# A change to a kernel

A Trainium2 kernel in Tile. Each change is traced through the code before it is run; then its result is given, and at the end why.

## The inputs

From the reference program:

~~~python
D_MODEL = 1024
BATCH = 1
SEQ = 1024
DEPTH = 1
D_FF = 2816
HEAD_DIM = 64
NSA_HEADS = 8
NSA_KV_GROUPS = 2
NSA_HPG = NSA_HEADS // NSA_KV_GROUPS
CMP_BLOCK = 32
CMP_STRIDE = 16
CMP_HIDDEN = 256
SEL_BLOCK = 64
SEL_TOP_N = 16
SEL_Q_BLOCK = 64
WINDOW = 512
WIN_Q_BLOCK = 128
FOX_HEADS = 8
FOX_Q_BLOCK = 128
MEM_LEN = 256
MEM_HEADS = 4
MEM_HEAD_DIM = D_MODEL // MEM_HEADS
NUM_BUCKETS = 32
MAX_DISTANCE = 128
RMS_EPS = 1e-6
NEG_INF = -1e30
FORCE_BONUS = 1e4
NSA_Q = NSA_HEADS * HEAD_DIM
NSA_KV = NSA_KV_GROUPS * HEAD_DIM
FOX_W = FOX_HEADS * HEAD_DIM
IN_SPLITS = (NSA_Q, NSA_KV, NSA_KV, NSA_KV, NSA_KV, NSA_KV, NSA_KV, 3 * NSA_HEADS,
             FOX_W, FOX_W, FOX_W, FOX_HEADS, D_MODEL, D_MODEL)
IN_WIDTH = NSA_Q + 6 * NSA_KV + 3 * NSA_HEADS + 3 * FOX_W + FOX_HEADS + 2 * D_MODEL
kernel_name = 'hybrid_nsa_fox_macaron'
~~~

The reference program's inputs, by name, type and shape:

~~~text
x: float32 [1, 1024, 1024]
mem: float32 [1, 256, 1024]
rel_bias_table: float32 [32, 8]
ffn1_norm: float32 [1, 1024]
ffn1_w_gate: float32 [1, 1024, 2816]
ffn1_w_up: float32 [1, 1024, 2816]
ffn1_w_down: float32 [1, 2816, 1024]
mix_norm: float32 [1, 1024]
mix_w_in: float32 [1, 1024, 4896]
mix_b_forget: float32 [1, 8]
cmp_pos_k: float32 [1, 32, 64]
cmp_pos_v: float32 [1, 32, 64]
cmp_k_w1: float32 [1, 2048, 256]
cmp_k_w2: float32 [1, 256, 64]
cmp_v_w1: float32 [1, 2048, 256]
cmp_v_w2: float32 [1, 256, 64]
w_up_nsa: float32 [1, 512, 1024]
w_up_fox: float32 [1, 512, 1024]
mix_w_out: float32 [1, 1024, 1024]
mem_q_norm: float32 [1, 1024]
mem_kv_norm: float32 [1, 1024]
mem_w_q: float32 [1, 1024, 1024]
mem_w_kv: float32 [1, 1024, 2048]
mem_w_o: float32 [1, 1024, 1024]
ffn2_norm: float32 [1, 1024]
ffn2_w_gate: float32 [1, 1024, 2816]
ffn2_w_up: float32 [1, 1024, 2816]
ffn2_w_down: float32 [1, 2816, 1024]
final_norm: float32 [1024]
~~~

## The kernel

This version passes the check below. Parts that the changes do not touch are left out, as marked.

~~~python
import math
from contextlib import ExitStack
import numpy as np
import concourse.bass as bass
import concourse.tile as tile
from concourse import mybir
from concourse.masks import make_identity
F32 = mybir.dt.float32
F32R = mybir.dt.float32r
BF16 = mybir.dt.bfloat16
AF = mybir.ActivationFunctionType
ALU = mybir.AluOpType
# ... lines 13 to 15 left out
P = 128
S = 1024
D = 1024
NT = S // P
KC = D // P
# ... lines 21 to 25 left out
_OFF = dict(qn=0, kc=512, vc=640, ks=768, vs=896, kw=1024, vw=1152, g=1280, qf=1304, kf=1816,
            vf=2328, f=2840, ga=2848, gb=3872)
VW = 288
RVL = 384
def _pack(a):
    units, index = [], {}
    def add(key, u):
        u = u.reshape(P, -1)
        if u.shape[1] < 1024:
            u = np.concatenate([u, np.zeros((P, 1024 - u.shape[1]), np.float32)], 1)
        index[key] = len(units)
        units.append(u)
    def col(key, w, c0, n=P):
        add(key, w[:, c0:c0 + n].reshape(-1, P, n).transpose(1, 0, 2))
    def ffn(n):
        for c in range(NFF):
            col(("g" + n, c), a[f"ffn{n}_w_gate"][0], c * P)
            col(("u" + n, c), a[f"ffn{n}_w_up"][0], c * P)
            add(("d" + n, c), a[f"ffn{n}_w_down"][0][c * P:(c + 1) * P])
    kv = a["mem_w_kv"][0]
    for c in range(8):
        col(("mk", c), kv, c * P)
    for ch in range(2):
        for j in range(4):
            add(("mv", ch, j), kv[j * 256:(j + 1) * 256, D + ch * 512:D + ch * 512 + 512]
                .reshape(2, P, 512).transpose(1, 0, 2))
    ffn("1")
    w = a["mix_w_in"][0]
    for n in ("kc", "vc", "ks", "kw"):
        col((n, 0), w, _OFF[n])
# ... lines 56 to 64 stand in the diff
    for n in ("k", "v"):
        for j in range(4):
            add(("c" + n, j), a[f"cmp_{n}_w1"][0][j * 512:(j + 1) * 512].reshape(4, P, 256).transpose(1, 0, 2))
    for n, k in (("ua", "w_up_nsa"), ("ub", "w_up_fox")):
        for c in range(4):
            add((n, c), a[k][0][:, c * 256:(c + 1) * 256].reshape(4, P, 2, P).transpose(1, 2, 0, 3))
    for n, k in (("wo", "mix_w_out"), ("mo", "mem_w_o")):
        for b in range(2):
            for ch in range(2):
                for j in range(2):
                    add((n, b, ch, j), a[k][0].reshape(2, 2, 2, P, D)[j, :, b, :, ch * 512:ch * 512 + 512].transpose(1, 0, 2))
    for c in range(8):
        col(("mq", c), a["mem_w_q"][0], c * P)
    ffn("2")
    return units, index
# ... lines 80 to 94 left out
def _arrays(inputs):
# ... lines 96 to 98 left out
    arrays = {
        "x": a["x"][0].reshape(NT, P, D),
        "mem": a["mem"][0].reshape(2, P, D),
        "w": np.stack(units),
        "gains": np.stack([a[n].reshape(D) for n in _NORMS]),
        "gmem": a["mem_kv_norm"].reshape(KC, P).T,
        "tbl": a["rel_bias_table"],
        "bf": a["mix_b_forget"].reshape(1, 8),
        "pos": np.stack([a["cmp_pos_" + n][0].reshape(16, P).T for n in "kv"]),
        "w2": np.stack([a[f"cmp_{n}_w2"][0].reshape(2, P, 64).transpose(1, 0, 2) for n in "kv"]),
# ... lines 109 to 121 left out
class Op:
    def __init__(self, on, run, after, uses, rank, delay, table):
        self.on, self.run, self.after, self.uses = on, run, after, uses
# ... lines 125 to 127 left out
        for a in after:
            a.heirs.append(self)
        for u in uses:
            u.users += 1
class Plan:
# ... lines 133 to 139 left out
    def op(self, on, run, reads=(), writes=(), rank=0.0, delay=0.0, table=None, hold=()):
        after, uses = {}, {}
        acc = [(x, False) for x in reads] + [(x, True) for x in writes]
        acc = [(x if isinstance(x, tuple) else (x, None), w) for x, w in acc]
        for (b, key), w in acc:
# ... lines 145 to 152 left out
        o = Op(on, run, list(after.values()), list(uses.values()), rank, delay, table)
        for (b, key), w in acc:
            if w:
                b.log = [e for e in b.log if key is not None and e[0] != key]
            b.log.append((key, o, w))
        self.ops.append(o)
# ... lines 159 to 178 left out
    def order(self, eps=60.0):
# ... lines 180 to 183 left out
        while len(done) < len(self.ops):
# ... lines 185 to 188 left out
            for o in ready:
# ... lines 190 to 192 left out
                for e in o.on:
# ... lines 194 to 196 left out
                    starts.append((t, o.rank, e, o))
# ... lines 198 to 206 left out
            for u in o.uses:
                pool, cap = self.caps[u.tag]
                if not u.open:
                    u.open, u.since = True, t
                    u.slot = self.pools[pool].pop(0)[1]
                    cap.pop(0)
                u.users -= 1
                u.until = max(u.until, o.end + 200.0)
                if not u.users:
                    for f in (self.pools[pool], cap):
                        f.append((u.until, u.slot))
# ... lines 218 to 225 left out
        return sorted(done, key=lambda o: o.start)
# ... lines 227 to 241 left out
class Halves:
# ... lines 243 to 248 left out
    def bufs(self, hf, k):
        return [self.t[hf][s][k // 2] for s in range(2)]
    def at(self, hf, k, a=0, b=512):
        return [self.t[hf][s][k // 2]()[:, (k % 2) * 512 + a:(k % 2) * 512 + b] for s in range(2)]
class Forms:
# ... lines 254 to 260 left out
    def bufs(self, i, k):
        return [self.t[i][s][k // 2] for s in range(2)]
    def at(self, i, k):
        return [self.t[i][s][k // 2]()[:, (k % 2) * 512:(k % 2) * 512 + 512] for s in range(2)]
class Block:
# ... lines 266 to 284 left out
    def buf(self, tag, dtype=F32):
        pool = TAGS[tag][0]
        n = {"u": 1024, "h": 512, "ps": 512, "sm": 8}[pool]
        return Buf(tag, lambda slot: self.pools[pool].tile([P, n], dtype, name=tag, tag=f"{pool}{slot}", bufs=1))
    def dram(self, shape, name):
        t = self.dr.tile(shape, F32, name=name)
        return Buf(None, lambda _: t)
# ... lines 292 to 298 left out
    def pe(self, ns, run, reads, writes):
        self.plan.op({"PE": ns}, lambda _: run(), reads, writes, self.r)
        self.r += ns * self.rate / 1000
    def act(self, n, run, reads, writes, count=1, sbuf=False, acc=False, table=None, rank=None, hold=()):
        ns = 0.833 * n + 53 * count + sbuf * 40 + 93 * acc
        self.plan.op({"ACT": ns}, lambda _: run(), reads, writes, self.r if rank is None else rank, table=table,
                     hold=hold)
    def dve(self, ns, run, reads, writes, rank=None, delay=0.0):
        self.plan.op({"DVE": ns}, lambda _: run(), reads, writes, self.r if rank is None else rank, delay)
    def pool(self, ns, run, reads, writes, rank=None):
        self.plan.op({"POOL": ns}, lambda _: run(), reads, writes, self.r if rank is None else rank)
    def dma(self, nbytes, run, reads, writes, rank=None):
        self.plan.op({"SP": max(60.0, nbytes / 350.0)}, lambda _: run(), reads, writes,
                     self.r if rank is None else rank, 2000.0)
    def mm3(self, out, a, b, first, last, more=False):
        mm = self.nc.tensor.matmul
        mm(out, a[0], b[0], start=first, stop=False, skip_group_check=more)
        mm(out, a[0], b[1], start=False, stop=False, skip_group_check=more)
        mm(out, a[1], b[0], start=False, stop=last, skip_group_check=more)
    def tr(self, out, src):
        k = src.shape[0]
        self.nc.tensor.transpose(out, src, self.ident[0:k, 0:k])
    def split(self, n, src, hi, lo, reads, wh, wl, scale=None, count=1, rank=None, sbuf=False):
        nc = self.nc
        sc = scale if callable(scale) else lambda: scale
        def f():
            for s, h in zip(src(), hi()):
                if scale is None:
                    nc.scalar.copy(h, s)
                else:
                    nc.scalar.activation(h, s, AF.Copy, scale=sc())
        def g():
            for s, h, l in zip(src(), hi(), lo()):
                if scale is None:
                    nc.vector.tensor_sub(l, s, h.bitcast(F32))
                else:
                    nc.vector.scalar_tensor_tensor(l, s, sc(), h.bitcast(F32), op0=ALU.mult, op1=ALU.subtract)
        self.act(n, f, reads, wh, count=count, rank=rank, sbuf=sbuf, hold=[b[0] if isinstance(b, tuple) else b for b in wl])
        self.dve(1.04 * n + 70 * count, g, list(reads) + list(wh), wl, rank=rank)
    def weight(self, key, lead=14.0, parts=1):
        nc = self.nc
        r = self.r - lead
        if key in self.kept:
            parts = [self.buf("w", F32R) for _ in range(2)]
            for b, d in zip(parts, self.kept[key]):
                self.dma(524288, lambda b=b, d=d: nc.sync.dma_start(b().bitcast(F32), d()), [d], [b], r)
            return parts
        raw, hi, lo = self.buf("wr"), self.buf("w", F32R), self.buf("w", F32R)
        if parts > 1:
            n = 1024 // parts
            for j in range(parts):
                cut = lambda b, j=j: [b()[:, j * n:j * n + n]]
                self.dma(4 * P * n, lambda c=cut, j=j: nc.sync.dma_start(c(raw)[0], self.io["w"][self.index[key]][:, j * n:j * n + n]),
                         [], [(raw, j)], r + 2 * j)
                self.split(n, lambda c=cut: c(raw), lambda c=cut: c(hi), lambda c=cut: c(lo), [(raw, j)], [(hi, j)], [(lo, j)],
                           rank=r + 4, sbuf=True)
            return hi, lo
        self.dma(524288, lambda: nc.sync.dma_start(raw(), self.io["w"][self.index[key]]), [], [raw], r)
        self.act(1024, lambda: nc.scalar.copy(hi(), raw()), [raw], [hi], sbuf=True, rank=r + 4, hold=[lo])
        self.dve(1135, lambda: nc.vector.tensor_sub(lo(), raw(), hi().bitcast(F32)), [raw, hi], [lo], rank=r + 4)
        return hi, lo
    def ahead_of(self, keys, r0, r1):
        r = self.r
        for n, key in enumerate(keys):
# ... lines 363 to 367 left out
    def gain(self, name, lead=20.0):
# ... lines 369 to 373 left out
    def wake(self, n):
        ps = self.buf("T4")
        def run():
            for _ in range(n):
                self.tr(ps()[:, 0:P], self.ident)
# ... lines 379 to 383 left out
        key = lambda j: j if parts > 1 else None
# ... lines 385 to 398 left out
    def norm_T(self, x, g, put, writes, key):
        xn = self.buf("xn")
        self.rms(x, g, xn, slack=1000.0)
        for j in range(2):
            ps = self.buf("T")
            def tr(ps=ps, j=j):
                for q in range(4):
                    self.tr(ps()[:, q * P:(q + 1) * P], xn()[:, (4 * j + q) * P:(4 * j + q + 1) * P])
# ... lines 407 to 411 left out
    def norm_into(self, x, g, H, t):
        hf, off = t // 4, (t % 4) * P
        put = lambda s, k: H.t[hf][s][k // 2]().rearrange("p (k t) -> p k t", k=2)[:, :, off:off + P]
        self.norm_T(x, g, put, lambda s, j: H.t[hf][s][2 * j:2 * j + 2], t % 4)
    def proj(self, key, hT, evac, lead=14.0):
        w = self.weight(key, lead)
        for hf in range(2):
            ps = self.buf("mm")
            for k in range(KC):
                def run(hf=hf, k=k, ps=ps):
                    self.mm3(ps(), [z()[:, k * P:(k + 1) * P] for z in w], hT.at(hf, k), k == 0, k == KC - 1)
                self.pe(681, run, list(w) + hT.bufs(hf, k), [ps])
            evac(hf, ps)
# ... lines 425 to 429 left out
    def left_sums(self, key0, key1, lead=12.0):
        nc = self.nc
        raw = [self.buf("wa") for _ in range(2)]
        for b, key in zip(raw, (key0, key1)):
# ... lines 434 to 451 left out
    def seven(self, key0, key1, F, use, apart=False):
# ... lines 453 to 455 left out
        vt = self.buf("vt")
        v, d = lambda: vt()[:, 0:512], lambda: vt()[:, 512:1024]
        def product(i, bank, first):
            w = make(i)
            for k in range(4):
                def run(k=k):
                    self.mm3(bank(), [w()[:, s * 512 + k * P:s * 512 + (k + 1) * P] for s in range(2)], F.at(i, k),
                             first and k == 0, k == 3, not first)
# ... lines 464 to 486 left out
    def norm_forms(self, x, g, F, t):
        nc, off, half = self.nc, (t % 4) * P, t // 4
# ... lines 489 to 491 left out
        for j in range(2):
            ps = self.buf("T4")
            def tr(ps=ps, j=j):
                for q in range(4):
                    self.tr(ps()[:, q * P:(q + 1) * P], xn()[:, (4 * j + q) * P:(4 * j + q + 1) * P])
# ... lines 497 to 504 left out
        part = lambda ij: F.raw[4 * ij[1] + t % 4]()[:, ij[0] * 512:ij[0] * 512 + 512]
# ... lines 506 to 522 left out
    def mix_pairs(self, F, pairs, ahead, between=lambda n: None):
        nc = self.nc
        def maker(keys):
# ... lines 526 to 532 left out
            def use(i, j, view, reads):
                d, gate = dst[i], keys[i][0] in ("ga", "gb")
# ... lines 535 to 552 left out
    def plain(self, F):
        hT = Halves(self, "h", F)
# ... lines 555 to 562 left out
    def load_rows(self, name, e, lead=8.0, rank=None):
# ... lines 564 to 574 left out
    def load_q(self, name, Q, hi_at, lead=14.0):
# ... lines 576 to 584 left out
    def ffn_up(self, n, F, between={}):
        nc, H = self.nc, NFF // 2
        gd = {i: self.dram([H, P, 512], f"gd{n}_{i}") for i in self.LEFT}
        def parts(c):
            sg = [self.buf("sg") for _ in range(2)]
            at = lambda i, j, sg=sg: sg[i]()[:, j * 512:j * 512 + 512]
            def gate(i, j, view, reads, sg=sg, at=at):
                self.act(512, lambda: nc.scalar.activation(at(i, j), view(), AF.Silu), reads, [(sg[i], j)], table="silu")
# ... lines 593 to 601 left out
            for i, parts in self.LEFT.items():
                src = [(sg[ji[1]], ji[0]) for ji in parts[:2]]
                part = lambda ji, at=at: at(ji[1], ji[0])
# ... lines 605 to 641 left out
        def load(i, k, m, lead=10.0):
# ... lines 643 to 669 left out
    def out_ahead(self, name, forms, r0, r1):
        r = self.r
        work = [(i, k) for i in forms for k in (0, 2)]
# ... lines 673 to 680 left out
        def load(i, k, m, lead=10.0):
# ... lines 682 to 689 left out
    def blocks_out(self, H, load, x, done, scale):
# ... lines 691 to 696 left out
        def stage(i, bank, first, evac):
            def one(k, q, t, g, w):
                def run():
                    self.mm3(bank[t](), [b()[:, q * 512 + t * P:q * 512 + (t + 1) * P] for b in g],
                             [b()[:, q * 512:q * 512 + 512] for b in w], first and k == 0, k == H - 1, not first)
# ... lines 702 to 740 left out
    def memory_kv(self, lead):
# ... lines 742 to 751 left out
        for j in range(4):
            ps = self.buf("T4")
            for q in range(2):
                k = 2 * j + q
                def tr(k=k, q=q, ps=ps):
                    for t, m in enumerate(ms):
                        self.tr(ps()[:, q * 256 + t * P:q * 256 + t * P + P], m()[:, k * P:k * P + P])
# ... lines 759 to 778 left out
        ps = self.buf("T")
        self.plan.op({"PE": 450}, lambda _, ps=ps: nc.tensor.matmul(ps()[:, 0:256], one()[:, 0:P], dg()[:, 0:256], start=True, stop=True),
                     [dg, one], [ps], late)
        self.act(256, lambda ps=ps: nc.scalar.copy(rb()[:, 0:256], ps()[:, 0:256]), [ps], [rb], rank=late)
# ... lines 783 to 786 left out
        at = lambda k, a, b: [mT[s][k // 4]()[:, (k % 4) * 256 + a:(k % 4) * 256 + b] for s in range(2)]
        def keys(c):
            w, ps, kt = self.weight(("mk", c), MK[c], 1 if c else 2), self.buf("mm"), self.buf("cc", F32R)
            for k in range(KC):
                def run(k=k):
                    self.mm3(ps()[:, 0:256], [z()[:, k * P:(k + 1) * P] for z in w], at(k, 0, 256), k == 0, k == KC - 1)
# ... lines 793 to 798 left out
        def values(ch):
# ... lines 800 to 805 left out
            for j in range(4):
                w = self.weight(("mv", ch, j))
                for t in range(2):
                    def run(j=j, t=t, w=w):
                        for q in range(2):
                            k = 2 * j + q
                            self.mm3(pv[t](), at(k, t * P, t * P + P), [z()[:, q * 512:q * 512 + 512] for z in w],
                                     k == 0, k == KC - 1)
                    self.pe(1362, run, list(w) + [mT[s][j // 2] for s in range(2)], [pv[t]])
            for t in range(2):
                vt = [self.buf("cc", F32R) for _ in range(2)]
# ... lines 817 to 822 left out
    def compress(self):
# ... lines 824 to 843 left out
        def chain(wi, which):
# ... lines 845 to 853 left out
            for half in range(2):
                flat = self.buf("flat")
                view = lambda flat=flat: flat().rearrange("p (a g n) -> p a g n", g=2, n=64)
                for g in range(2):
                    def add(g=g, half=half, v=view, kc=kc, pos=pos):
                        src = kc[g]().rearrange("p (n a two) -> p a two n", a=8, two=2)
                        nc.vector.tensor_tensor(v()[:, :, g, 0:63], src[:, :, 0, half:half + 63],
                                                pos()[:, 8 * half:8 * half + 8].unsqueeze(2).to_broadcast([P, 8, 63]), op=ALU.add)
# ... lines 862 to 867 left out
            for j in range(4):
                w1 = self.weight(("c" + which, j))
                def run(j=j, w1=w1, fl=fl, ph=ph):
                    for q in range(4):
                        a = 4 * j + q
                        self.mm3(ph()[:, 0:256], [z()[:, (a % 8) * P:(a % 8 + 1) * P] for z in fl[a // 8]],
                                 [z()[:, q * 256:(q + 1) * 256] for z in w1], a == 0, a == 15)
# ... lines 875 to 885 left out
            self.dve(340, lambda u=u, v=v: nc.vector.scalar_tensor_tensor(u(), u(), 1.0, v(), op0=ALU.add, op1=ALU.mult),
                     [(vu, 0)], [(vu, 1)], delay=1400.0)
            pt = self.buf("T")
            def tr(u=u, pt=pt):
                for q in range(2):
                    self.tr(pt()[:, q * P:(q + 1) * P], u()[:, q * P:(q + 1) * P])
            self.pe(218, tr, [(vu, 1)], [pt])
            ht = self.buf("cs", F32R)
            self.split(256, lambda pt=pt: [pt()[:, 0:256]], lambda ht=ht: [ht()[:, 0:256]], lambda ht=ht: [ht()[:, 256:512]],
                       [pt], [(ht, 0)], [(ht, 1)], scale=0.5)
            wv = lambda q, w2=w2: [w2()[:, s * P + q * 64:s * P + q * 64 + 64] for s in range(2)]
            hv = lambda q, a, b, ht=ht: [ht()[:, s * 256 + q * P + a:s * 256 + q * P + b] for s in range(2)]
            if which == "k":
                po = self.buf("mm")
                def run(po=po, wv=wv, hv=hv):
                    for q in range(2):
                        self.mm3(po()[0:64, 0:P], wv(q), hv(q, 0, P), q == 0, q == 1)
                self.pe(650, run, [w2, ht], [po])
                at = [(g, slice(64 * e, 64 * e + 64)) for g in range(2) for e in range(2)]
                def out(po=po, at=at):
                    for g, e in at:
                        nc.scalar.copy(kcc[g]()[e, 0:64], po()[0:64, 64 * g:64 * g + 64])
# ... lines 908 to 912 left out
            else:
                for g in range(2):
                    po = self.buf("mm")
                    def run(g=g, po=po, wv=wv, hv=hv):
                        for q in range(2):
                            self.mm3(po()[0:64, 0:64], hv(q, 64 * g, 64 * g + 64), wv(q), q == 0, q == 1)
                    self.pe(650, run, [w2, ht], [po])
                    for a in range(2):
                        v, yes = vcs[a][g], slice(64 * a, 64 * a + 64)
                        self.split(64, lambda po=po: [po()[0:64, 0:64]], lambda v=v, yes=yes: [v()[yes, 0:64]],
                                   lambda v=v, yes=yes: [v()[yes, 64:P]], [po], [(v, 0)], [(v, 1)])
        return [lambda: chain(0, "k"), lambda: chain(1, "v")]
    def bias_rows(self):
# ... lines 926 to 932 left out
        ps = self.buf("mm")
# ... lines 934 to 936 left out
        row = self.dram([1, 8 * RVL], "rvrow")
        self.rv = self.dram([P, 8 * RVL], "rv")
        self.dma(12288, lambda: nc.sync.dma_start(row().rearrange("o (h u) -> (o h) u", u=RVL), neg()[0:8, 0:RVL]), [neg], [row])
        self.dma(1572864, lambda: nc.sync.dma_start(self.rv(), row().to_broadcast([P, 8 * RVL])), [row], [self.rv])
    def small_columns(self, hT, V):
        nc = self.nc
        self.gate = self.keep([P, NT, 24], "gate")
        area = self.buf("area")
        gf = lambda: area()[:, 0:NT * 32].rearrange("p (t n) -> p t n", n=32)
        ws = [self.weight(("sv", j)) for j in range(3)]
        for t in range(NT):
            ps = self.buf("mm")
            off = (t % 4) * P
            for j, (k0, k1) in enumerate(((0, 3), (3, 6), (6, 8))):
                def run(t=t, k0=k0, k1=k1, off=off, ps=ps):
                    for k in range(k0, k1):
                        w = [z()[:, (k - k0) * VW:(k - k0 + 1) * VW] for z in ws[k0 // 3]]
                        self.mm3(ps()[:, 0:VW], hT.at(t // 4, k, off, off + P), w, k == 0, k == KC - 1)
                self.pe(400 * (k1 - k0), run, list(ws[j]) + sum([hT.bufs(t // 4, k) for k in range(k0, k1)], []), [ps])
            v4 = lambda s, t=t: [V[j // 2][j % 2]()[:, t * P + 64 * s:t * P + 64 * s + 64] for j in range(4)]
            vb = [(V[j // 2][j % 2], t // 4) for j in range(4)]
            self.split(256, lambda ps=ps: [ps()[:, 64 * j:64 * j + 64] for j in range(4)], lambda v=v4: v(0), lambda v=v4: v(1),
                       [ps], vb, vb, count=4)
            self.act(32, lambda t=t, ps=ps: nc.scalar.copy(gf()[:, t, :], ps()[:, 2 * P:VW]), [ps], [(area, t)])
        gate = self.gate
        self.act(192, lambda: nc.scalar.activation(gate(), gf()[:, :, 0:24], AF.Tanh, scale=0.5), [area], [gate], table="exp")
        def fin():
            nc.vector.tensor_scalar(gate(), gate(), 0.5, 0.5, op0=ALU.mult, op1=ALU.add)
            nc.vector.tensor_scalar_mul(gate()[:, 0, 0:8], gate()[:, 0, 0:8], self.rowmask)
        self.dve(400, fin, [], [gate])
        self.forget(area, gf)
    def forget(self, area, gf):
# ... lines 969 to 978 left out
        def one():
            nc.vector.tensor_tensor(z(), gf()[:, :, 24:32], bf().unsqueeze(1).to_broadcast([P, NT, 8]), op=ALU.add)
# ... lines 981 to 998 left out
        ps, pt, one = self.buf("mm"), self.buf("mm"), self.ones(self.r)
# ... lines 1000 to 1005 left out
        self.pe(110, lambda: self.tr(pt()[0:64, 0:P], cs()[:, 0:64]), [cs], [pt])
        self.dve(210, lambda: nc.vector.tensor_copy(ct()[0:64, 0:P], pt()[0:64, 0:P]), [pt], [ct])
        self.cd = self.dram([8, S], "cd")
        self.dma(32768, lambda: nc.sync.dma_start(self.cd().rearrange("h (b p) -> (h b) p", p=P), ct()[0:64, 0:P]), [ct], [self.cd])
    def proj_q(self, key, hT, Q, hi_at, **k):
        def evac(hf, ps):
            sl = slice(hf * 512, hf * 512 + 512)
            for e in range(2):
                h0 = hi_at[e]
                self.split(512, lambda e=e: [ps()[64 * e:64 * e + 64, :]], lambda e=e, h0=h0: [Q[e]()[h0:h0 + 64, sl]],
                           lambda e=e, h0=h0: [Q[e]()[64 - h0:128 - h0, sl]], [ps], [(Q[e], hf)], [(Q[e], hf)], scale=-0.125)
        self.proj(key, hT, evac, **k)
    def proj_k(self, key, hT, K1, K2, **k):
        nc = self.nc
        def evac(hf, ps):
            sl = slice(hf * 512, hf * 512 + 512)
            for e in range(2):
                src = lambda e=e: ps()[64 * e:64 * e + 64, :]
                def copies(e=e, src=src):
                    for a in (0, 64):
                        nc.scalar.copy(K1[e]()[a:a + 64, sl], src())
                self.act(1024, copies, [ps], [(K1[e], hf)], count=2)
                def rest(e=e, src=src):
                    nc.vector.tensor_sub(K2[e]()[0:64, sl], src(), K1[e]()[0:64, sl].bitcast(F32))
                def again(en, e=e, src=src):
                    if en == "DVE":
                        nc.vector.tensor_sub(K2[e]()[64:P, sl], src(), K1[e]()[64:P, sl].bitcast(F32))
                    else:
                        nc.scalar.copy(K2[e]()[64:P, sl], K2[e]()[0:64, sl].bitcast(F32))
# ... lines 1035 to 1054 stand in the diff
        def evac(hf, ps):
            t = self.buf("t")
            self.act(512, lambda: nc.scalar.activation(t(), ps(), AF.Tanh, scale=0.5), [ps], [t], table="exp")
            self.dma(262144, lambda: nc.sync.dma_start(self.gd[name][c]()[:, hf * 512:hf * 512 + 512], t()),
                     [t], [(self.gd[name][c], hf)])
        self.proj(key, hT, evac, **k)
    def group(self, kind, i, nb, r, Q, K1, K2, V, bias, out, unit, last=True, k0=0, tri=False, edge=False, extra=None, gate=None):
        nc = self.nc
        mm = nc.tensor.matmul
        rank = self.r
        pe = lambda ns, run, reads, writes: self.plan.op({"PE": ns}, lambda _: run(), reads, writes, rank)
        keys = lambda bs, b: [(x, h) for x in bs for h in range((b + 3) // 4)]
        p, m, l = [self.buf("p") for _ in range(2)], [self.buf("sm") for _ in range(2)], self.buf("sm")
        total = 0.0
        row = [nb[e] * P for e in range(2)]
        for e in range(2):
# ... lines 1071 to 1073 left out
            for j, (b, w) in enumerate(pieces):
                end = j == len(pieces) - 1
                st = self.buf("s")
                def scores(e=e, b=b, w=w, st=st):
                    q = Q[e]()[:, i[e] * P:(i[e] + 1) * P]
                    c = w * P
                    ks = slice((k0 + b) * P, (k0 + b) * P + c)
                    mm(st()[:, 0:c], q, K1()[:, ks], start=True, stop=False)
                    mm(st()[:, 0:c], q, K2()[:, ks], start=False, stop=True)
# ... lines 1083 to 1090 left out
                def biased(e=e, b=b, w=w, j=j, st=st):
                    at = b * P if kind == "fox" else S - row[e] + b * P
                    add = self.edge[:, 0:w * P] if edge and not j else bias[e]()[:, at:at + w * P]
                    self.ttr_min(p[e]()[:, b * P:(b + w) * P], st()[:, 0:w * P], add,
# ... lines 1095 to 1100 left out
        def over():
            nc.vector.reciprocal(l()[:, 0:2], l()[:, 0:2])
            if gate is not None:
                nc.vector.tensor_mul(l()[:, 0:2], l()[:, 0:2], gate())
        self.dve(100 if gate is None else 240, over, [self.gate] if gate else [], [l], rank)
# ... lines 1106 to 1118 left out
        def put(v, y, stop=False, to=slice(0, 256)):
            mm(pv()[:, to], v, y, start=unit["fresh"], stop=stop)
            unit["fresh"] = False
        for j, (b0, n) in enumerate(banks):
            pt, hi, lo = self.buf("T"), self.buf("pt", F32R), self.buf("pt", F32R)
            cols = [(b, e) for b in range(n) for e in range(2) if b0 + b < nb[e]]
            size = len(cols) * P
            def tr(b0=b0, cols=cols, pt=pt):
                for k, (b, e) in enumerate(cols):
                    self.tr(pt()[:, k * P:(k + 1) * P], p[e]()[:, (b0 + b) * P:(b0 + b + 1) * P])
            pe(109 * len(cols), tr, p, [pt, self.turn])
            cut = lambda x, w=size: [x()[:, 0:w]]
            self.split(size, lambda x=pt, c=cut: c(x), lambda x=hi, c=cut: c(x), lambda x=lo, c=cut: c(x),
                       [pt], [hi], [lo], rank=rank)
            if extra and j == len(banks) - 1:
                pe(240, lambda: [put(extra[1](), y()) for y in extra[2]], extra[0], [pv])
            def prod(b0=b0, n=n, j=j, hi=hi, lo=lo, size=size):
                for b in range(n):
                    v, w = V()[:, (k0 + b0 + b) * P:(k0 + b0 + b + 1) * P], min(256, size - b * 256)
                    stop = last and j == len(banks) - 1 and b == n - 1
                    for y in (hi, lo):
                        put(v, y()[:, b * 256:b * 256 + w], stop and y is lo, slice(256 - w, 256))
            pe(120 * len(cols), prod, [hi, lo] + keys([V], k0 + b0 + n), [pv])
            total += 229 * len(cols)
        if last:
            t, (oc, key) = self.buf("t"), out
            def halves():
                for j in range(2):
                    nc.scalar.copy(t()[0:64, j * 256:j * 256 + 256], pv()[64 * j:64 * j + 64, 0:256])
            def add():
                if kind == "fox":
                    nc.gpsimd.tensor_add(oc()[r:r + 64, i[0] * P:i[0] * P + 256], t()[0:64, 0:256], t()[0:64, 256:512])
                else:
                    for e in range(2):
                        nc.gpsimd.tensor_add(oc()[64 * e:64 * e + 64, i[0] * P:i[0] * P + P],
                                             t()[0:64, e * P:e * P + P], t()[0:64, 256 + e * P:256 + e * P + P])
            self.act(512, halves, [pv], [t], count=2, rank=rank)
            self.pool(740 if kind == "fox" else 980, add, [t], [(oc, key)], rank)
        self.r += total * self.rate / 1000
    def blocks_rows(self, c, Q, kcc, be):
        nc, out, zs = self.nc, [self.buf("zt", F32R) for _ in range(2)], []
        z = self.buf("zz")
        for e in range(2):
            ps, m, l = self.buf("mm"), self.buf("sm"), self.buf("sm")
# ... lines 1163 to 1170 left out
            def biased(e=e, ps=ps, rows=rows):
                w = be()[:, e * P + 56:e * P + 120]
                w = bass.AP(tensor=w.tensor, offset=w.offset, ap=[w.ap[0], [-8, 8], [1, 64]])
                nc.vector.tensor_tensor(rows(), ps().rearrange("p (i c) -> p i c", c=64), w, op=ALU.add)
# ... lines 1175 to 1179 left out
            self.dve(602, lambda l=l, rows=rows: nc.vector.tensor_reduce(l()[:, 0:8], rows(), axis=AX, op=ALU.add), [(z, e)], [l])
            def over(l=l, h=2 * c + e):
                nc.vector.reciprocal(l()[:, 0:8], l()[:, 0:8])
                nc.vector.tensor_mul(l()[:, 0:8], l()[:, 0:8], self.gate()[:, :, h])
            self.dve(300, over, [self.gate], [l])
            self.dve(602, lambda l=l, rows=rows, wide=wide: nc.vector.tensor_tensor(rows(), rows(), wide(l), op=ALU.mult), [l], [(z, e)])
        for j in range(2):
            ps = self.buf("T")
            def tr(j=j, ps=ps):
                for k in range(2):
                    for e in range(2):
                        at = e * 512 + (2 * j + k) * P
                        self.tr(ps()[:, (2 * k + e) * P:(2 * k + e + 1) * P], z()[:, at:at + P])
            self.pe(436, tr, [z], [ps])
            self.split(512, lambda ps=ps: [ps()], lambda j=j: [out[j]()[:, 0:512]], lambda j=j: [out[j]()[:, 512:1024]], [ps],
                       [(out[j], 0)], [(out[j], 1)])
        return out
    def ttr_min(self, out, a, b, init, acc):
        self.nc.vector.tensor_tensor_reduce(out=out, in0=a, in1=b, op0=ALU.add, op1=ALU.min,
                                            scale=1.0, scalar=init, accum_out=acc)
    def side(self, r0, r1, work):
        d = (r1 - r0) / max(1, len(work))
        for n, f in enumerate(work):
            self.r, self.rate = r0 + n * d, d / 10.9
            f()
        self.r, self.rate = r1, 1.0
    def attention(self, hT, kcs, Q, K, V):
# ... lines 1207 to 1213 stand in the diff
        def fox_set(j, at):
            s, r, work = dict(Q=u("Q"), K1=u("K1"), K2=u("K2"), V=u("V")), self.r, []
            self.r = at
            if ("kf", j) in self.raw:
# ... lines 1218 to 1224 stand in the diff
                work.append(lambda: self.proj_q(("qf", j), hT, s["Q"], (0, 64)))
            self.r = r
            return s, work
        def finish(c, oc):
            if c == 7:
                self.oc.append(oc)
                return
            d = self.dram([P, S], f"od{c}")
            self.dma(524288, lambda: nc.sync.dma_start(d(), oc()), [oc], [d])
            self.oc.append(d)
        for c in range(4):
            r0 = self.r
            bias, be = [self.buf("b") for _ in range(2)], self.buf("be")
            self.r = r0 - 6
            self.bias_tile(c, bias, be)
            if c == 1:
                for n, k in zip(("ks", "kw"), K):
                    self.r = r0 + KLATE
                    self.load_k((n, 0), *k, (1,))
            g, h = c // 2, 2 * c
            self.r = r0 - ZLEAD
            zt = self.blocks_rows(c, Q, kcs[0][g], be)
            if c < 3:
                Qn, h0, work = u("Q"), 64 * ((c + 1) // 2), []
                self.r = r0 + 45.0
                self.load_q(("qn", c + 1), Qn, (h0, h0))
# ... lines 1251 to 1257 stand in the diff
            for i in range(NT):
                k0, unit = max(0, i - 4), {}
                com = dict(kind="nsa", i=(i, i), r=64 * g, Q=Q, unit=unit, bias=bias, out=(oc, i))
                self.group(nb=(i + 1, i + 1), K1=K[0][0][g], K2=K[0][1][g], V=V[0][g], last=False,
                           gate=lambda i=i, h=h: self.gate()[:, i, 8 + h:10 + h], **com)
                t, at, vc = zt[i // 4], (i // 2 % 2) * 256, kcs[1][i % 2][g]
                self.group(nb=(i + 1 - k0,) * 2, K1=K[1][0][g], K2=K[1][1][g], V=V[1][g], k0=k0, edge=i >= 4,
                           extra=([t, vc], vc, [lambda s=s, t=t, at=at: t()[:, s * 512 + at:s * 512 + at + 256] for s in range(2)]),
                           gate=lambda i=i, h=h: self.gate()[:, i, 16 + h:18 + h], **com)
            self.rate = 1.0
            finish(c, oc)
            self.side(r0, r1, work)
            if c < 3:
                Q = Qn
        for j in range(4):
            r0, cur, work = self.r, fox, []
            if j < 3:
                fox, work = fox_set(j + 1, r0 + FLOAD[1])
            else:
                work = self.combine_a()
            work += gate(GATES[4 + j])
            r1 = r0 + 27.0 + 10.9 * len(work)
            self.r, self.rate = r0, (r1 - r0) / 27.0
            oc = self.buf("oc")
            for e in range(2):
                cb = self.buf("b")
                self.dma(524288, lambda j=j, e=e, cb=cb: nc.sync.dma_start(cb(), self.cd()[2 * j + e:2 * j + e + 1, :].to_broadcast([P, S])),
                         [self.cd], [cb], self.r - 6)
                for m in range(4):
                    self.group("fox", (2 * m, 2 * m + 1), (2 * m + 1, 2 * m + 2), 64 * e, [cur["Q"][e]] * 2, cur["K1"][e],
                               cur["K2"][e], cur["V"][e], [cb, cb], (oc, (e, m)), {}, tri=True)
            self.rate = 1.0
            finish(4 + j, oc)
            self.side(r0, r1, work)
# ... lines 1292 to 1307 left out
    def heads_out(self, c):
        nc, src = self.nc, self.oc[c]
# ... lines 1310 to 1315 left out
        self.split(1024, lambda: [raw()], lambda: [o[0]()], lambda: [o[1]()], [raw], [o[0]], [o[1]])
        return o
    def up(self, name, gname, c, o, w, put):
# ... lines 1319 to 1321 left out
        for hf in range(2):
            sl = slice(hf * 512, hf * 512 + 512)
            ps = self.buf("mm")
            for k in range(4):
                def run(k=k, ps=ps, sl=sl):
                    at = ((c % 2) * 4 + k) * P
                    self.mm3(ps(), [z()[:, at:at + P] for z in w], [z()[:, sl] for z in o[k]], k == 0, k == 3)
                self.pe(681, run, list(w) + o[k], [ps])
            dst, wr, more = put(hf)
            self.dve(602, lambda ps=ps, sl=sl, dst=dst: nc.vector.scalar_tensor_tensor(
                dst(), tg()[:, sl], 1.0, ps(), op0=ALU.add, op1=ALU.mult), [ps, tg], wr)
            more()
    def combine_a(self):
        self.va = [self.buf("va") for _ in range(8)]
        o = []
        def part(j):
            if not j:
                o.extend(self.heads_out(c) for c in range(4))
            w = self.weight(("ua", j))
            for c in (2 * j, 2 * j + 1):
                self.up("ua", "ga", c, o, w, lambda hf, c=c: (
                    lambda: self.va[c]()[:, hf * 512:hf * 512 + 512], [(self.va[c], hf)], lambda: None))
        return [lambda j=j: part(j) for j in range(4)]
    def left_forms(self, Y, q, part, bufs, late):
        nc = self.nc
        for i, parts in Forms.LEFT.items():
            src, rank = [bufs(*ab) for ab in parts[:2]], self.r + late.get(i, 0.0)
            if len(parts) == 1:
                val, rd = lambda parts=parts: part(*parts[0]), src
            else:
                t = self.buf("fs")
                self.sum_on(512, t, lambda parts=parts: part(*parts[0]), lambda parts=parts: part(*parts[1]), parts[2], src, [t], rank)
# ... lines 1354 to 1356 left out
            self.split(512, lambda val=val: [val()], lambda to=to, cut=cut: cut(to[0]), lambda to=to, cut=cut: cut(to[1]), rd,
                       [(to[0], q % 2)], [(to[1], q % 2)], sbuf=True, rank=rank)
    def combine_b(self):
# ... lines 1360 to 1362 left out
        for q in range(4):
            w = self.weight(("ub", q))
# ... lines 1365 to 1368 left out
            for b in range(2):
                c = 2 * q + b
                def put(hf, c=c, b=b, at=at, key=key):
                    va, sl = self.va[c], slice(hf * 512, hf * 512 + 512)
                    y = lambda: at(hf, b)
                    def more():
                        def add(en):
                            (nc.gpsimd if en == "POOL" else nc.vector).tensor_add(y(), y(), va()[:, sl])
                        self.plan.op({"DVE": 603, "POOL": PADD}, add, [(va, hf)], [key(hf, b)], self.r)
# ... lines 1378 to 1381 left out
    def cross(self, F):
        nc = self.nc
        Y, kept = Forms(self, "F"), {}
        out = [[self.dram([P, 2, 512], f"or{hf}{h}") for h in range(4)] for hf in range(2)]
        def queries(h):
            q = []
            for c in range(2 * h, 2 * h + 2):
                raw, hl, d = self.buf("kr"), [self.buf("q", F32R) for _ in range(2)], self.raw["mq", c]
                for hf in range(2):
                    sl = slice(hf * 512, hf * 512 + 512)
                    self.dma(262144, lambda raw=raw, d=d, sl=sl: nc.sync.dma_start(raw()[:, sl], d()[:, sl]), [(d, hf)], [(raw, hf)])
                    self.split(512, lambda raw=raw, sl=sl: [raw()[:, sl]], lambda hl=hl, sl=sl: [hl[0]()[:, sl]],
                               lambda hl=hl, sl=sl: [hl[1]()[:, sl]], [(raw, hf)], [(hl[0], hf)], [(hl[1], hf)], scale=-0.0625, sbuf=True)
                q.append(hl)
            return q
        def head(h):
            kt, vt, qs = self.buf("kv", F32R), self.buf("kv", F32R), queries(h)
            raw = [self.buf("or") for _ in range(2)]
            for j in range(2):
# ... lines 1401 to 1403 left out
                self.dma(262144, lambda j=j: nc.sync.dma_start(
                    vt()[:, j * 512:j * 512 + 512].bitcast(F32).rearrange("p (s n) -> p s n", s=2),
                    self.vd[h // 2][j]()[:, :, (h % 2) * 256:(h % 2) * 256 + 256]), [self.vd[h // 2][j]], [(vt, j)], self.r - 12)
            for hf in (1, 0):
                pts = [self.buf("T") for _ in range(2)]
                for q in range(4):
                    tok = slice((4 * hf + q) * P, (4 * hf + q + 1) * P)
# ... lines 1411 to 1428 left out
                    def tr(p=p, q=q, pts=pts):
                        for b in range(2):
                            self.tr(pts[b]()[:, q * P:(q + 1) * P], p()[:, b * P:(b + 1) * P])
                    self.pe(218, tr, [p], [(x, q) for x in pts])
                pt = []
# ... lines 1434 to 1438 left out
                for j in range(2):
# ... lines 1440 to 1446 left out
                    def copy(en, j=j, po=po, o=o):
                        (nc.scalar.copy if en == "ACT" else nc.vector.tensor_copy)(o()[:, j * 512:j * 512 + 512], po())
# ... lines 1449 to 1469 left out
    def run(self):
        nc, io = self.nc, self.io
        xd = [self.dram([P, D], f"xd{t}") for t in range(NT)]
        self.gd = {n: [self.dram([P, S], f"{n}{c}") for c in range(8)] for n in ("ga", "gb")}
        self.raw = {}
        late = [4, 5, 6, 7, 0, 1, 2, 3]
        def load(src, reads=None, order=range(NT), lead=16.0):
            x = [self.buf("x") for _ in range(NT)]
            for j, t in enumerate(order):
                self.dma(524288, lambda t=t: nc.sync.dma_start(x[t](), src(t)), [reads[t]] if reads else [], [x[t]],
                         self.r - lead + j if type(lead) is float else lead[j])
# ... lines 1481 to 1492 left out
        values = [keys.pop(), keys.pop()][::-1]
# ... lines 1494 to 1498 left out
        x = load(lambda t: io["x"][t], order=late, lead=XR)
        F = Forms(self, "F")
# ... lines 1501 to 1509 left out
        self.ahead_of([(n, c) for c in range(4) for n in ("vf", "qf") if n not in FOX] + [("ga", c) for c in range(2, 8)]
                      + [("gb", c) for c in range(2 * NB, 8 - FIRST)], *WAT)
        gd = self.ffn_up("1", F, {2: values[0], 3: values[1]})
        x = []
        self.r += 170.0
        F = Forms(self, "F")
        F.kept = [self.dram([P, 4, 512], f"kept{j}") for j in range(2)]
# ... lines 1517 to 1521 left out
        V = [[self.buf("V", F32R) for _ in range(2)] for _ in range(2)]
        Q = [self.buf("Q", F32R) for _ in range(2)]
        pairs = [(("ga", 0), ("ga", 1)), (("kc", 0), ("vc", 0)), (("ks", 0), ("kw", 0)),
                 (("qn", 0), ("qn", 1)), (("qn", 2), ("qn", 3))] + [(("gb", 2 * j), ("gb", 2 * j + 1)) for j in range(NB)]
# ... lines 1526 to 1535 left out
        self.small_columns(hT2, V)
        chains[1]()
        for n, k in zip(("ks", "kw"), K):
            self.load_k((n, 0), *k, (0,))
        self.load_q(("qn", 0), Q, (0, 0))
        for _ in range(G0):
            self.proj_gate(self.gates.pop(0), hT2)
        self.attention(hT2, self.compressed, Q, K, V)
# ... lines 1544 to 1547 left out
        F = Forms(self, "F")
# ... lines 1549 to 1555 left out
        F = Forms(self, "F")
# ... lines 1557 to 1573 left out
        def second(t, out):
# ... lines 1575 to 1581 left out
            def rstd():
                nc.gpsimd.tensor_scalar_add(st()[:, 2:3], st()[:, 1:2], EPS)
                nc.gpsimd.tensor_tensor(st()[:, 3:4], st()[:, 0:1], st()[:, 2:3], op=ALU.add)
# ... lines 1585 to 1589 left out
            held.append(scale)
        def last(t, out):
# ... lines 1592 to 1598 left out
            held.pop()((st, 0))
            self.pool(300, lambda: nc.gpsimd.tensor_scalar_add(st()[:, 2:3], st()[:, 1:2], EPS), [(st, 1)], [(st, 2)])
            def rstd():
                nc.gpsimd.tensor_tensor(st()[:, 3:4], st()[:, 0:1], st()[:, 2:3], op=ALU.add)
# ... lines 1603 to 1609 left out
        self.load_x = lambda order: load(lambda t: xd[t](), xd, order=order)
        self.ffn_down("2", gd, x, final)
        for o in self.plan.order():
            o.run(o.engine)
GLEAD = 20.0
OGAIN = 45.0
OUTB, MOAT = (1, 3, 4, 2, 6, 5, 7), (200.0, 440.0)
HLATE = {1: 0.0, 3: 5.0, 4: 10.0, 2: 20.0, 6: 30.0, 5: 40.0, 7: 50.0}
ZLATE = {4: 4.0, 1: 14.0, 2: 22.0, 6: 30.0, 7: 40.0}
XLATE = {4: 4.0, 1: 14.0, 2: 22.0, 6: 30.0, 7: 40.0}
CAHEAD = 4
OUTA, WOAT = (1, 3, 4, 5, 2, 6, 7), (20.0, 140.0)
FLATE = {3: 27.0, 4: 31.0, 1: 37.0, 6: 43.0, 7: 47.0}
FOX, FLOAD = ("kf",), (52.0, 27.0)
# ... lines 1624 to 1630 stand in the diff
KLATE, ZLEAD = 45.0, 11.0
CLAG, CRATE, CEND, KEEP = 11.0, 1.4, 40.0, 3
LATER = {4: 6.0, 2: 9.0, 1: 14.0, 6: 7.0, 7: 22.0}
def build(nc, arrays, index):
    import concourse.tile as _tile
    io = {}
    for name, a in arrays.items():
        io[name] = nc.dram_tensor(f"in_{name}_dram", a.shape, mybir.dt.from_np(a.dtype), kind="ExternalInput").ap()
    io["out"] = nc.dram_tensor("out_0_dram", (NT, P, D), F32, kind="ExternalOutput").ap()
    with _tile.TileContext(nc) as tc, ExitStack() as ctx, tc.manual_schedule():
        Block(ctx, tc, io, index).run()
    return {f"in_{n}_dram": a for n, a in arrays.items()}
def kernel(**inputs):
    import concourse.bacc as _bacc
# ... lines 1645 to 1649 left out
    return r.results[0]["out_0_dram"].reshape(1, S, D)
~~~

## The check

Each version is built for the chip and then run in the instruction-level simulator with its race detector on. The run must end, and the outputs must be finite and agree with the reference within bounds. A version can fail by a data race, a semaphore race, a deadlock, NaN or inf, wrong values, a read of memory that it has not written, or a refusal by the build. The simulator fills memory that was never written with NaN and refuses most reads of bytes that still belong to an earlier tile. Tile gives a tile its slot at its first write; tiles of one tag take their slots in the order in which the code first writes them, while other ready work may be reordered; a deadlock over slots is found when the kernel is built.

## Change 1, to the kernel above

~~~diff
--- before.py
+++ after.py
@@ -56,9 +56,11 @@
     small = np.concatenate([w[:, _OFF[n]:_OFF[n] + k] for n, k in (("vs", P), ("vw", P), ("g", 24), ("f", 8))], 1)
     for j, (k0, k1) in enumerate(((0, 3), (3, 6), (6, 8))):
         add(("sv", j), small[k0 * P:k1 * P].reshape(-1, P, VW).transpose(1, 0, 2))
-    for n in ("qn", "qf", "kf", "vf"):
+    for n in ("qn", "qf", "kf"):
         for c in range(4):
             col((n, c), w, _OFF[n] + c * P)
+    for j in range(4):
+        add(("vf", j), w[2 * j * P:2 * (j + 1) * P, _OFF["vf"]:_OFF["vf"] + 512].reshape(2, P, 512).transpose(1, 0, 2))
     for n in ("ga", "gb"):
         for c in range(8):
             col((n, c), w, _OFF[n] + c * P)
@@ -1035,20 +1037,35 @@
                 self.dve(602, rest, [ps, (K1[e], hf)], [(K2[e], hf)])
                 self.plan.op({"DVE": 602, "ACT": 520}, again, [ps, (K1[e], hf)], [(K2[e], hf)], self.r)
         self.proj(key, hT, evac, **k)
-    def proj_v(self, key, hT, V, **k):
-        nc = self.nc
-        def evac(hf, ps):
-            vt, pt = self.buf("t"), self.buf("mm")
-            self.act(512, lambda: nc.scalar.copy(vt(), ps()), [ps], [vt])
-            def tr():
-                for q in range(4):
-                    self.tr(pt()[:, q * P:(q + 1) * P], vt()[:, q * P:(q + 1) * P])
-            self.pe(436, tr, [vt], [pt])
+    def values_fox(self, hT):
+        nc = self.nc
+        self.vf = d = self.dram([8, P, S], "vf")
+        def part(n):
+            ps, ts = [self.buf("mm") for _ in range(2)], (2 * n, 2 * n + 1)
+            for j in range(4):
+                w = self.weight(("vf", j), GLEAD)
+                for t, b in zip(ts, ps):
+                    def run(j=j, t=t, b=b, w=w):
+                        off = (t % 4) * P
+                        for q in range(2):
+                            k = 2 * j + q
+                            self.mm3(b(), hT.at(t // 4, k, off, off + P), [z()[:, q * 512:q * 512 + 512] for z in w], k == 0, k == KC - 1)
+                    self.pe(1370, run, list(w) + hT.bufs(t // 4, 2 * j), [b])
+            for t, b in zip(ts, ps):
+                v = self.buf("kr", F32R)
+                at = lambda s, v=v: [v().rearrange("p (h n) -> p h n", n=P)[:, :, 64 * s:64 * s + 64]]
+                self.split(512, lambda b=b: [b().rearrange("p (h n) -> p h n", n=64)], lambda at=at: at(0), lambda at=at: at(1),
+                           [b], [(v, 0)], [(v, 1)])
+                self.dma(524288, lambda t=t, v=v: nc.sync.dma_start(
+                    d().rearrange("h p (t n) -> p h t n", n=P)[:, :, t, :], v().bitcast(F32).rearrange("p (h n) -> p h n", n=P)),
+                    [v], [(d, t)])
+        return [lambda n=n: part(n) for n in range(4)]
+    def load_v(self, V, j):
+        for hf in range(2):
             for e in range(2):
-                v = lambda s, e=e: [V[e]()[:, hf * 512:hf * 512 + 512].rearrange("p (t n) -> p t n", n=P)[:, :, 64 * s:64 * s + 64]]
-                self.split(256, lambda e=e: [pt().rearrange("p (q h d) -> p q h d", h=2, d=64)[:, :, e, :]],
-                           lambda v=v: v(0), lambda v=v: v(1), [pt], [(V[e], hf)], [(V[e], hf)])
-        self.proj(key, hT, evac, **k)
+                sl = slice(hf * 512, hf * 512 + 512)
+                self.dma(262144, lambda e=e, sl=sl: self.nc.sync.dma_start(V[e]()[:, sl].bitcast(F32), self.vf()[2 * j + e][:, sl]),
+                         [(self.vf, t) for t in range(4 * hf, 4 * hf + 4)], [(V[e], hf)])
     def proj_gate(self, key, hT, **k):
         nc = self.nc
         name, c = key
@@ -1207,7 +1224,7 @@
         nc = self.nc
         gates = self.gates
         u = lambda tag, n=2: [self.buf(tag, F32R) for _ in range(n)]
-        self.oc = []
+        self.oc, values = [], self.values_fox(hT)
         def gate(n):
             keys = [gates.pop(0) for _ in range(min(n, len(gates)))]
             return [lambda k=k: self.proj_gate(k, hT, lead=GLEAD) for k in keys]
@@ -1218,7 +1235,9 @@
                 self.load_k(("kf", j), s["K1"], s["K2"], (0, 1))
             else:
                 work.append(lambda: self.proj_k(("kf", j), hT, s["K1"], s["K2"]))
-            work.append(lambda: self.proj_v(("vf", j), hT, s["V"], lead=GLEAD))
+            self.r = at + VLATE
+            self.load_v(s["V"], j)
+            self.r = at
             if ("qf", j) in self.raw:
                 self.load_q(("qf", j), s["Q"], (0, 64))
             else:
@@ -1251,7 +1270,7 @@
                 self.r = r0
             else:
                 fox, work = fox_set(0, r0 + FLOAD[0])
-            work += gate(GATES[c])
+            work += [values.pop(0) for _ in range(VALS[c])] + gate(GATES[c])
             r1 = r0 + 51.0 + 10.9 * len(work)
             self.r, self.rate = r0, (r1 - r0) / 51.0
             oc = self.buf("oc")
@@ -1624,7 +1643,7 @@
 WAT = 160.0, 430.0
 MRANK, MK = 9.0, (21.0, 21.0, 20.0, 16.0, 16.0, 14.0, 14.0, 16.0)
 XR, XN = (-14.0, -10.0, -6.0, -2.0, 11.0, 14.0, 17.0, 20.0), (0.0, 5.0, 12.0, 15.0, 16.0, 21.0, 28.0, 32.0)
-GATES = (3, 3, 2, 0, 0, 0, 0, 0)
+GATES, VALS, VLATE = (3, 2, 0, 0, 1, 1, 1, 0), (0, 1, 2, 1), 0.0
 MLATE = {3: 17.0, 4: 17.0, 1: 25.0, 6: 29.0, 7: 33.0}
 FIRST = 2
 G0, AHEAD, MAHEAD, NB = 0, 2, 2, 2
~~~

### Trace

1. The diff, hunk by hunk.
- `_pack`: "vf" leaves the `col` loop. Four units `("vf", j)` take rows 256j to 256j+255 and columns 2328 to 2839.
- `proj_v` goes. `values_fox` adds a DRAM tile `vf` [8, P, S] and four closures, each with two "mm" banks, "w" tiles, two "kr" tiles and two stores. `load_v` adds four loads into `V`.
- `attention`: `values = self.values_fox(hT)`.
- `fox_set`: the `work.append` of `proj_v` becomes a direct call, `self.load_v(s["V"], j)`.
- The loop over c: `work` gains `VALS[c]` closures.
- Constants: `GATES`, `VALS = (0, 1, 2, 1)`, `VLATE = 0.0`.

2. Packing. A slice of [256, 512] reshapes to (2, P, 512) and transposes to (P, 2, 512), which is 1024 columns, so no padding is added. Column q*512+n of partition p holds w[(2j+q)*128+p, 2328+n]. The key names ("vf", 0..3) are unchanged, so the `ahead_of` list in `run` still finds them in `index`. If they are in `self.kept`, `weight` returns two F32R tiles whatever the column meaning. The format agrees with the use `z()[:, q * 512:q * 512 + 512]`.

3. Matmuls in `part(n)`. For n=0 the tokens are t=0,1; for n=2, t=4,5; for n=3, t=6,7. The stationary operand is `hT.at(t // 4, k, off, off + P)`, [128, 128], and the moving one is [128, 512]. The output is [128, 512] fp32, exactly one 2 KiB bank. k runs 0,1 at j=0 and 6,7 at j=3. `start` is true only for the first product at k=0 and `stop` only for the last at k=7. Could the two open groups clear each other's written bits? The Trainium skill's PSUM page says a first matmul clears only its own bank over the quadrants written, and `ps` holds two separate "mm" buffers. They do not interfere.

4. Read list of the matmul: `hT.bufs(t // 4, 2 * j)` names `t[hf][s][j]`. Both k=2j and k=2j+1 have k//2 = j, so one entry covers both. This matches the addresses in `at`.

5. Split. The source is [P, 8, 64]. The high part goes to columns 128h to 128h+63 and the low part to 128h+64 to 128h+127 of a "kr" tile, which `cross` already uses at width 1024. ScalarE and VectorE read PSUM and write SBUF, both legal, and VectorE has only one PSUM input. The subtraction reads `(v, 0)` and writes `(v, 1)`; the store reads all of `v`, so it follows both.

6. DRAM layout. The store puts row p, head h, block t at `vf[h, p, t*128 : t*128+128]`, high then low. `load_v` copies `vf[2j+e][:, sl]` into `V[e]()[:, sl]`. The removed code placed head e of pair j at `hf*512 + q*128 + 64*s`, with the token as partition. `group` reads `V()[:, (k0 + b0 + b) * P : ...]`. Layout and head numbers agree. Each element of the store's destination is named once.

7. Counts. `VALS` sums to 4, equal to the four closures. The new `GATES` sums to 3+2+0+0+1+1+1+0 = 8, as did 3+3+2, so no gate is missed. `GATES[4 + j]` reaches index 7, which exists.

8. Slots. A part keeps two "mm" banks through four weight loads, whereas the removed `evac` added its transpose bank beside `ps`. The caps of "mm", "w" and "kr" are in left-out lines, so a planner deadlock is neither shown nor excluded.

9. Who writes `vf` before each load? `Plan.op` forms `after` from the logs when it is called, then executes `b.log.append((key, o, w))`. A read can therefore depend only on writes recorded earlier in Python order; rank does not add an edge. Are all eight stores recorded before the first `load_v`?
- c=0: `VALS[0]` is 0, so no closure is taken.
- c=1: one closure enters `work`; `self.side(r0, r1, work)` runs part(0), recording `(d, 0)` and `(d, 1)`.
- c=2: two closures; part(1) and part(2) record t=2,3,4,5.
- c=3: the else branch calls `fox_set(0, r0 + FLOAD[0])` first. Inside it `load_v(s["V"], 0)` runs at once, not as a lambda in `work`. Only afterwards does `work += [values.pop(0) ...]` take part(3), and it runs in `self.side` at the end of the iteration.

10. The load with j=0, hf=0 reads keys 0 to 3, all recorded, and is ordered. The load with hf=1 reads keys 4 to 7 and columns 512 to 1023 of `vf[0]` and `vf[1]`. Keys 4 and 5 have writers. Keys 6 and 7, columns 768 to 1023, have none in the log. Could `VLATE` or the start rank protect the read? `VLATE` is 0.0, and a rank would only move the operation. The later store of part(3) writes `(d, 6)`, finds these loads in the log as earlier readers, and is put behind them. The order is therefore fixed the wrong way: load, then store. Issue order is sorted from that plan, so the emitted program also has the read first, and dependency tracking preserves that order.

11. Could those bytes have another writer? `self.vf` is a fresh DRAM tile, and the only line writing it is the store in `part`. No fill precedes it. Columns 768 to 1023 for heads 0 and 1 are read unwritten, and the simulator holds NaN there.

12. Later sets. j=1, 2, 3 call `fox_set` from the second loop, after the `side` of c=3, so all eight stores are recorded and ordered before their loads. Only fox pair 0 is hit. Its `group` calls with m=3 multiply by blocks 6 and 7 of `V`, so NaN would spread into head outputs 0 and 1 for the last tokens, had the read been let through.

13. Weighing. The arithmetic, layout, bank use and counts hold. The slot question stays open on unseen caps. The fault in steps 9 to 11 occurs on every schedule: the load for pair 0, second half, comes before the store of token blocks 6 and 7. It will be met first as a read of never-written memory, with NaN as its consequence. The forecast is failure by an unwritten read.

Verdict before the run: it reads memory that it has not written, or goes out of bounds (chance of passing: 4 in 100).

### Result

The version produced NaN or inf.

~~~text
NonfiniteError: vf_243 has 32768 nan elements, 50%
~~~

## Trying a fix

Steps 9 to 11 found this fault. The message's 32768 NaN elements, 50% of the read, are 128 partitions by columns 768 to 1023 of one [128, 512] load of `vf`. All four closures must be recorded before `fox_set(0, ...)`, so `VALS` must finish by c=2.

~~~diff
--- before.py
+++ after.py
@@ -1644,5 +1644,5 @@
 MRANK, MK = 9.0, (21.0, 21.0, 20.0, 16.0, 16.0, 14.0, 14.0, 16.0)
 XR, XN = (-14.0, -10.0, -6.0, -2.0, 11.0, 14.0, 17.0, 20.0), (0.0, 5.0, 12.0, 15.0, 16.0, 21.0, 28.0, 32.0)
-GATES, VALS, VLATE = (3, 2, 0, 0, 1, 1, 1, 0), (0, 1, 2, 1), 0.0
+GATES, VALS, VLATE = (3, 2, 0, 0, 1, 1, 1, 0), (0, 1, 3, 0), 0.0
 MLATE = {3: 17.0, 4: 17.0, 1: 25.0, 6: 29.0, 7: 33.0}
 FIRST = 2
~~~

The closure counts still sum to four, and all eight stores of `vf` are now in the log before `load_v` for pair 0, so both halves wait for their writers. Iteration c=2 now has three side works, as c=1 has. The new risk is pressure on "mm", "w" and "kr" slots, whose caps are left out. The layout held in the trace, so a pass is likely. Chance of passing: 87 in 100.

The patched version passed the check.

The run confirms the new order: all eight stores are recorded before the first `load_v`, and the slots held (not run on a chip). The patch cures the fault and gives up only part 3's place at c=3. "`VALS` must finish by c=2" is too strong: c=3 could also record part 3 before calling `fox_set`. That the message's read is one pair 0 load is likely, since it names only the tile.

## Why change 1 failed

`Plan.op` builds `after` from the operations already in a buffer's log, and `b.log.append((key, o, w))` comes later, so a load waits only on stores recorded before it in Python order. Before the change `proj_v` wrote `V` directly from a closure in `work`, and `side` ran it before the fox groups that read `V` were recorded. By the code, a chip would be harmed too: pair 0 would take whatever the DRAM held for token blocks 6 and 7.

The trace in hindsight. The forecast named the right fault, but the result is classed as NaN or inf, not as an unwritten read. The message words it as NaN found in `vf`, the consequence that step 13 named, rather than as a refused read. Step 9 decided it, by comparing the immediate `fox_set` call at c=3 with the later `side`; steps 10 and 11 narrowed it to the unwritten columns.

Step 13's guess at how the fault would be reported missed. Steps 9 and 10 rested partly on left-out lines of `Plan.op`; the results agree with them. Step 8 left slots open: the failing version got past the build, and the patched version passed with the same parts. Step 12's spread of NaN was not reached. The trace named no second fault, and the pass showed none.

To carry over. When a change stages data through DRAM and a planner takes its dependencies from recording order, list for each load call the writers recorded before it. Check especially a call made immediately against producers that wait in a deferred work list.
